# A change to a kernel

A Trainium2 kernel in raw Bass. Each change is traced through the code before it is run; then its result is given, and at the end why.

## The inputs

From the reference program:

~~~python
D_MODEL = 1024
BATCH = 1
SEQ = 256
DEPTH = 1
GRID_W = 64
CTX_LEN = 256
N_HEADS = 4
D_KEY = D_MODEL // 2
D_VAL = D_MODEL
HEAD_K = D_KEY // N_HEADS
HEAD_V = D_VAL // N_HEADS
DECAY_RANK = 16
DECAY_TAU = 16.0
CHUNK = 64
D_CONV = D_MODEL
CONV_W = 3
D_FF = ((-(-8 * D_MODEL // 3)) + 255) // 256 * 256
EPS = 1e-6
IN_SPLITS = (D_KEY, D_KEY, D_VAL, D_VAL, 2 * DECAY_RANK, D_CONV, D_CONV, D_CONV, D_MODEL, D_MODEL)
N_IN = sum(IN_SPLITS)
Q_BLOCK = 128
D_FF_2 = 2816
FFN_RES_WEIGHT = 0.5
ADA_SUBLAYERS = 3
ADA_WIDTH = ADA_SUBLAYERS * 3 * D_MODEL
MLA_HEADS = 8
MLA_Q_RANK = 256
MLA_KV_RANK = 128
MLA_NOPE = 64
MLA_ROPE = 32
MLA_V = 64
ROPE_THETA = 10000.0
CA_HEADS = 8
CA_HEAD_DIM = 64
CA_LEFT_CHUNKS = 8
CA_BAND = CA_LEFT_CHUNKS + 1
MAX_REL_DIST = 256
CA_WIDTH = CA_HEADS * CA_HEAD_DIM
MLA_OUT_WIDTH = MLA_HEADS * MLA_V
W_IN_COLS = MLA_Q_RANK + MLA_KV_RANK + MLA_ROPE + 3 * CA_WIDTH + 2 * D_MODEL
NEG_INF = -1e30
_drawn_inputs = setup_inputs
def setup_inputs(seed=0):
    out = dict(first_inputs(seed))
    for name, value in second_inputs(seed + 1).items():
        if name != "x":
            out[name + "_2"] = value
    return out
def setup_inputs(seed=0):
    import zlib
    import numpy as np
    out = dict(_drawn_inputs(seed))
    spreads = {}
    factors = {'ctx': 2.909,
     'c_ctx': 4.092,
     'b_ada': 4.261,
     'g_mix': 6.292,
     'w_dec_up': 3.168,
     'b_dec': 38.377,
     'g_head': 64.0,
     'g_ffn': 29.118,
     'g_final': 2.794,
     'mla_q_norm_2': 8.0,
     'mla_kv_norm_2': 3.252,
     'rel_bias_2': 4.617,
     'ffn2_norm_2': 3.999}
    for name, (base, spread) in spreads.items():
        noise = np.random.default_rng([zlib.crc32(name.encode()), seed]).standard_normal(out[name].shape)
        drawn = base * np.exp(spread * noise) if base else spread * noise
        out[name] = __import__('jax').numpy.asarray(drawn.astype(out[name].dtype))
    for name, factor in factors.items():
        out[name] = (out[name] * factor).astype(out[name].dtype)
    return out
~~~

## The kernel

This version passes the check below. Parts that the changes do not touch are left out, as marked.

~~~python
import math
from contextlib import ExitStack
import concourse.bass as bass
from concourse import mybir
F32 = mybir.dt.float32
F32R = mybir.dt.float32r
U32 = mybir.dt.uint32
I32 = mybir.dt.int32
ALU = mybir.AluOpType
ACT = mybir.ActivationFunctionType
AX = mybir.AxisListType
P = 128
D = 1024
T = 256
TT = T // P
KD = D // P
EPS = 1e-6
H1, HK, HV = 4, 128, 256
RANK = 16
# ... lines 20 to 24 left out
NOPE, ROPE, VD = 64, 32, 64
HR = ROPE // 2
QH = NOPE + ROPE
NEG = -1e30
QR, KVR = 256, 128
UC = 256
RING = 3
# ... lines 32 to 49 left out
    banks, held, before = [], {}, []
    for n, (kind, m) in enumerate(plan):
        if n == 0:
            b = [0]
        elif kind in DUAL:
            b = [4, 7] if n % 2 == 0 else [5, 6]
        elif kind in ("uq", "ukv"):
            b = [0, 1, 2, 3]
        elif kind in ("bra", "brb"):
# ... lines 59 to 71 left out
    for kind, _ in plan:
        if kind in DVE_EVACS:
# ... lines 74 to 92 left out
NADA1, NADAF, NADA2 = 16, 10, 12
# ... lines 94 to 102 left out
GATE_UNITS = [0, 12, 24, 36, 48]
NORM_UNITS = {2: (4, 8), 3: (16, 20), 4: (28, 32), 5: (40, 44)}
VEC = {"g_mix": 0, "g_ffn": 8, "ffn1_norm_2": 16, "mix_norm_2": 24, "ffn2_norm_2": 32,
       "b_dec": 40, "w_conv": 48, "mla_q_norm_2": 72, "mla_kv_norm_2": 74}
NVEC = 75
PARTIAL = {2: 0, 5: 2}
BROWS = 48 + 72
ADA2_STEP = [1, 3, 5, 7]
def build(nc, a, out):
    with ExitStack() as ctx:
        def sb(name, shape, dt=F32):
            return ctx.enter_context(nc.sbuf_tensor(name, shape, dt))
        def sem(name):
            return ctx.enter_context(nc.semaphore(name))
        X = sb("X", [P, TT, D])
        raw = [sb(f"raw{i}", [P, KD * UC]) for i in range(RING)]
        whi = [sb(f"whi{i}", [P, KD * UC], F32R) for i in range(RING)]
        wlo = [sb(f"wlo{i}", [P, KD * UC], F32R) for i in range(RING)]
        ada_raw = sb("ada_raw", [P, KD, UC])
# ... lines 122 to 125 left out
        KB = 256
        arena = sb("arena", [P, 87 * KB])
        ones = sb("ones", [P, P])
        twin = [ctx.enter_context(nc.psum_tensor(f"twin{i}", [P, 2, 512], F32)) for i in range(4)]
        bank = [twin[i // 2][:, i % 2, :] for i in range(8)]
        def at(kb, words):
            return arena[:, int(kb * KB):int(kb * KB) + words]
        def at3(kb, *shape):
            n = math.prod(shape)
            v = at(kb, n)
            if len(shape) == 2:
                return v.rearrange("p (a b) -> p a b", a=shape[0])
            if len(shape) == 3:
                return v.rearrange("p (a b c) -> p a b c", a=shape[0], b=shape[1])
            return v
        ident = at(85, P)
# ... lines 142 to 149 left out
        vec = cols(80)
        bcol = cols(BROWS)
        c3 = cols(KD, 3)
        shift = cols(2, KD)
        scale = cols(2, KD)
# ... lines 155 to 165 left out
        acc = at(0, 20 * UC)
        GR = at(20, D)
        ada0 = [at3(8 * j, KD, UC) for j in range(8)]
        ctxX = at3(64, TT, D)
# ... lines 170 to 176 stand in the diff
        sigb = at3(32, KD, T)
        qT1 = at3(40, H1, T)
        kT1 = at3(44, H1, T)
        siga = at3(40, KD, T)
        kTc = at3(48, H1, T)
        Eb = [at(52 + 2 * g, 512) for g in range(4)]
        Lb = [at(60 + 2 * g, 512) for g in range(4)]
# ... lines 184 to 186 left out
        scT = [at3(68 + 2 * x, TT, 2, P) for x in range(2)]
        later_S = [[at(kb, 512) for kb in kbs] for kbs in ((32, 34, 36), (38, 8, 10))]
        Mc, Ml = [at(81, 512), at(68, 512)], [at(83, 512), at(70, 512)]
        Xr = at3(52, TT, D)
        msk64 = at(72, 512)
# ... lines 192 to 198 stand in the diff
        cbS = [Xf[:, 0:512], at(77, 512)]
        ccS = [Xf[:, 512:1024], at(79, 512)]
        uS, yS = Xf[:, 1024:1536], Xf[:, 1536:2048]
        finrow = [at(52, D), at(56, D)]
        start_h = [[at(8 * q + 2 * s, 512).rearrange("p (k t) -> p k t", k=2) for q in range(4)] for s in range(2)]
# ... lines 204 to 222 left out
        U = at(72, 2048)
# ... lines 224 to 241 left out
        landed = [sem(f"landed{i}") for i in range(RING)]
        hi_ready = sem("hi_ready")
        lo_ready = sem("lo_ready")
        unit_used = sem("unit_used")
        act_evac = sem("act_evac")
# ... lines 247 to 249 left out
        pool_chain = sem("pool_chain")
# ... lines 251 to 253 left out
        ada_sum = sem("ada_sum")
# ... lines 255 to 259 left out
        dec_in = sem("dec_in")
        xr_in = sem("xr_in")
        u_in = sem("u_in")
# ... lines 263 to 269 stand in the diff
        vec_done = sem("vec_done")
        as_mm = sem("as_mm")
# ... lines 272 to 279 left out
        h_done = sem("h_done")
        h_dve = sem("h_dve")
        hhi_done = sem("hhi_done")
        hlo_done = sem("hlo_done")
        zd_mm = sem("zd_mm")
        z_abs = sem("z_abs")
        z_log = sem("z_log")
        z_min = sem("z_min")
# ... lines 288 to 290 left out
        eq_done = sem("eq_done")
        ek_done = sem("ek_done")
        ktc_tr = sem("ktc_tr")
# ... lines 294 to 368 left out
        def ring(u):
            return u % RING
# ... lines 371 to 422 left out
        def _(sp):
            def load_unit(u, kind, n):
# ... lines 425 to 431 stand in the diff
                sp.dma_start(ada_raw[:], ada_source(n)).then_inc(ada_landed, 16)
            def load_ffn(f):
# ... lines 434 to 437 left out
                def load(u, i, src, k):
                    sp.wait_ge(lo_ready, lin(3, i, u - RING + 1))
                    sp.dma_start(raw[ring(u)][:].rearrange("p (k w) -> p k w", k=k), src)\
                        .then_inc(landed[ring(u)], 16)
# ... lines 442 to 445 left out
                def step(i, m):
# ... lines 447 to 449 left out
                    if f < 2:
# ... lines 451 to 457 left out
                        sp.dma_start(ada_raw[:], w[:, :, piece(UC, i, c0 - UC * m, UC)]).then_inc(ada_landed, 16)
# ... lines 459 to 465 left out
            for s, name in enumerate(("c", "c_ctx", "c_2")):
                src = a[name] if name == "c_ctx" else a[name].rearrange("o n -> (o n)")
                sp.dma_start(craw[:, s, :], src.rearrange("(p k) -> p k", k=KD)).then_inc(c_in, 16)
            def load_start(j):
# ... lines 470 to 475 stand in the diff
                n = math.prod(v.shape) // P
                src = bass.AP(tensor=v.tensor, offset=0, ap=[[P, n], [1, P]])
                sp.dma_start(vrows[r0:r0 + n, :], src).then_inc(vec_in, 16)
# ... lines 479 to 490 stand in the diff
                    load_unit(u, kind, n)
                if (kind, n) == ("gla_out", 0):
# ... lines 493 to 515 left out
            sp.wait_ge(stored, 64)
        def hidden_part(v, m):
# ... lines 518 to 525 stand in the diff
            return 2 * n + q + 1 if q < 2 else 2 * q + n + 1
        def norm_bank(n, b):
# ... lines 528 to 544 left out
        def gla_pass(g):
            d, p = divmod(g, 2)
            return d, p, [c if d == 0 else NC - 1 - c for c in range(NC)]
        def middle_and_last(d):
            return (CH // 2 - 1, CH - 1) if d == 0 else (CH // 2, 0)
        def state(g, n):
            return Eb[g] if n == 0 else later_S[g % 2][n - 1]
        def kv_order(g, n):
# ... lines 553 to 558 stand in the diff
        def _(pool):
            n_chain = [0]
            def link(ins):
                n_chain[0] += 1
                ins.then_inc(pool_chain, 1)
                pool.wait_ge(pool_chain, n_chain[0])
# ... lines 565 to 613 left out
            def load_ada(n):
                if n:
# ... lines 616 to 621 stand in the diff
                dst = acc[:, UC * ada_pos(n):UC * ada_pos(n) + UC]
                pool.wait_ge(*ada_landing(n))
                v = ada_raw
                link(nc.gpsimd.tensor_tensor(v[:], v[:], c3[:, :, s:s + 1].to_broadcast([P, KD, UC]), ALU.mult))
# ... lines 626 to 631 stand in the diff
                                    pattern=[[-1, P]], channel_multiplier=1).then_inc(ident_done, 1)
            nc.gpsimd.memset(one, 1.0)
# ... lines 634 to 643 left out
                                         fill=0.0, base=-CH, pattern=[[0, CH]], channel_multiplier=1))
            link(nc.gpsimd.affine_select(out=causal[1][:, 0:CH], in_=causal[1][:, 0:CH], compare_op=ALU.is_ge,
# ... lines 646 to 668 stand in the diff
            gate_bias(1)
# ... lines 670 to 677 left out
            for j, w in ((0, QR), (1, KVR)):
                pool.wait_ge(act_evac, EV2[j][1])
# ... lines 680 to 689 left out
        def _(act):
            n_chain = [0]
            def link(ins):
                n_chain[0] += 1
                ins.then_inc(act_chain, 1)
# ... lines 695 to 707 stand in the diff
                    if n < 2:
                        act.wait_ge(x_in[n], 16)
                        run(wlo[1 + n][:, D * t:D * t + D], (ctxX if n == 0 else X)[:, t, :], ACT.Square,
# ... lines 711 to 732 left out
            def modulate(n):
                h, (hi, lo) = HF, norm_dest(n)
                act.wait_ge(as_done, n - 1)
                def affine(k, o):
                    return run(o[:, k, :], bank[norm_bank(n, k // 2)][:, k % 2 * T:k % 2 * T + T], ACT.Identity,
                               bias=shift[:, 0, k:k + 1], scale=scale[:, 0, k:k + 1])
# ... lines 739 to 746 left out
            def start_quarter(q):
                h, ks = start_h[1][q], slice(2 * q, 2 * q + 2)
                act.wait_ge(start_mod, q + 1)
                act.wait_ge(tr_done, start_turned(0, q))
                for m in range(2):
                    k = 2 * q + m
                    ins = run(h[:, m, :], bank[norm_bank(0, q)][:, T * m:T * m + T], ACT.Identity,
                              bias=shift[:, 1, k:k + 1], scale=scale[:, 1, k:k + 1])
                ins.then_inc(h_done, 1)
                act.wait_ge(h_done, q + 1)
                run(B_hi[:, ks, :], h).then_inc(hhi_done, 1)
                act.wait_ge(h_dve, q + 1)
                run(A_hi[:, ks, :], start_h[0][q]).then_inc(hhi_done, 1)
# ... lines 760 to 762 left out
            def evac1(u):
                kind, n = P1[u]
                eng, count = EV1[u]
                b = BANKS1[u]
                act.wait_ge(unit_used, u + 1)
# ... lines 768 to 774 stand in the diff
                elif kind == "v":
                    run(v_l[:, :, UC * n:UC * n + UC], b3[0])
                    run(v_c[:, :, UC * n:UC * n + UC], b3[1]).then_inc(act_evac, 1)
                elif kind == "q":
                    run(qT1[:, two, :], b3[0], scale=float(HK) ** -0.5).then_inc(act_evac, 1)
                elif kind in ("cb", "cc"):
                    if n >= 2:
                        act.wait_ge(v_done, n - 1)
                    run((cbS if kind == "cb" else ccS)[n % 2], bank[b[0]][:]).then_inc(act_evac, 1)
                elif kind == "conv_out":
                    run(yT[:, two, :], b3[0]).then_inc(act_evac, 1)
# ... lines 786 to 789 left out
                elif kind in ("ga", "gb"):
                    run((siga if kind == "ga" else sigb)[:, two, :], b3[0], ACT.Sigmoid).then_inc(act_evac, 1)
# ... lines 792 to 798 left out
            def conv_tap(n):
                act.wait_ge(dve_evac, EV1[P1.index(("ch", n))][1])
                for m in range(2):
# ... lines 802 to 816 stand in the diff
                    ins = run(v, v, ACT.Exp, scale=-1.0)
                link(ins)
                for v in (Eb[g], Lb[g], Eb[g + 1], Lb[g + 1]):
                    run(v, v, ACT.Ln, bias=1.0).then_inc(z_log, 1)
            def decays(g):
                d = g // 2
                act.wait_ge(scan_done, g + 1)
                R, E = pair3(Mc[g % 2]), pair3(Eb[g])
                lo, hi = slice(0, T - 1), slice(1, T)
                run(E[:, :, lo] if d == 0 else E[:, :, hi], R[:, :, hi] if d == 0 else R[:, :, lo], ACT.Exp,
                    scale=1.0 / 16).then_inc(ex_done, 1)
# ... lines 828 to 830 left out
                run(Lb[g], Ml[g % 2], ACT.Exp, scale=-1.0 / 16).then_inc(eq_done, 1)
# ... lines 832 to 834 left out
            def ctx_key_tokens(g):
                act.wait_ge(ktc_tr, g + 1)
                run(Eb[g], bank[g][:]).then_inc(ktc_sb, 1)
            def scale_state(g, n):
                d, p, order = gla_pass(g)
# ... lines 840 to 842 left out
                for h in range(2):
                    v = S[:, HV * h:HV * h + HV]
                    ins = run(v, v, scale=alpha[:, g, h, c:c + 1])
                ins.then_inc(s_scaled, 1)
# ... lines 847 to 859 stand in the diff
                    decays(3)
# ... lines 861 to 908 left out
            def second():
# ... lines 910 to 953 left out
                for n2 in range(N2):
# ... lines 955 to 970 left out
                    for half in range(2):
                        g = head_group(n2, half)
                        if g is not None:
                            act.wait_ge(qk_tr, g + 1)
                            dst = (qT2 if g < 4 else kT2)[0:QH, 2 * (g % 4):2 * (g % 4) + 2, :]
                            run(dst, bank[6 + g % 2][0:QH, :].rearrange("p (h t) -> p h t", h=2)).then_inc(qk_sb, 1)
                        slot = job_slot(n2, half)
                        if slot is not None and slot < NJ:
                            j = slot
                            kind, t, heads = JOBS[j]
                            K = P * (t + 1)
# ... lines 982 to 996 left out
                    if P2[n2] in (("bra", 0), ("bra", 1)):
                        v = (siga2, sigb2)[P2[n2][1]]
                        act.wait_ge(act_evac, EV2[n2 - 1][1] if n2 == P2.index(("bra", 0)) else EV2[n2 - 2][1])
# ... lines 1000 to 1005 left out
            def merge_high(kk, m):
                g = 2 * kk + m
                act.wait_ge(ot_tr, g + 1)
                k = 4 * kk + 2 * m
# ... lines 1010 to 1029 stand in the diff
                    split(u + 2)
                gla_front(u)
# ... lines 1032 to 1059 left out
        def _(pe):
            def mm(o, l, r, start, stop, **kw):
                return nc.tensor.matmul(o, l, r, start=start, stop=stop, **kw)
            def three(o, w, x, stat_w, first, last, **kw):
                (wh, wl), (xh, xl) = w, x
                for j, (p, q) in enumerate(((wh, xh), (wh, xl), (wl, xh))):
                    l, r = (p, q) if stat_w else (q, p)
                    ins = mm(o, l, r, first and j == 0, last and j == 2, **kw)
                return ins
# ... lines 1069 to 1092 left out
            A, B = (A_hi, A_lo), (B_hi, B_lo)
# ... lines 1094 to 1111 left out
            def gate(r):
                g0 = GATE_UNITS[r]
                pe.wait_ge(*ada_done(g0 + 3))
# ... lines 1115 to 1119 left out
            def shift_and_scale(n, b):
                pe.wait_ge(*ada_done(NORM_UNITS[n][1] + 3))
                for x in range(2):
                    for k in range(KD):
                        c = UC * ada_pos(NORM_UNITS[n][x]) + P * k
                        ins = mm(bank[b][:, KD * x + k:KD * x + k + 1], acc[:, c:c + P], one, True, True)
                ins.then_inc(as_mm, 1)
            def wait_banks(u, before, ev):
# ... lines 1128 to 1147 stand in the diff
                    for h in range(2):
                        c = P * (2 * t + h)
                        ins = nc.tensor.transpose(bank[g][:, c:c + P], src[:, h, P * t:P * t + P], ident)
                ins.then_inc(done, 1)
            def ctx_state(g):
                d, p, order = gla_pass(g)
# ... lines 1154 to 1162 left out
            def chunk_state(g, n):
                d, p, order = gla_pass(g)
# ... lines 1165 to 1179 left out
            def scores(g):
                d, p, order = gla_pass(g)
# ... lines 1182 to 1184 left out
                for h in range(2):
                    for c in range(NC):
                        for x in range(2):
                            js = CH * c + CH // 2 * x
                            i0, ni = (CH * c, CH) if x == d else (js, CH // 2)
                            r0, c0 = js % P, P * (2 * (c // 2) + h) + i0 % P
# ... lines 1191 to 1193 left out
            def inside_chunks(g):
                d, p, order = gla_pass(g)
# ... lines 1196 to 1201 left out
            def between_chunks(g):
                d, p, order = gla_pass(g)
                q3 = pair3(Qb[g])
                pe.wait_ge(s_scaled, kv_order(g, 2))
                for t in range(TT):
                    for h in range(2):
                        for c in (2 * t, 2 * t + 1):
                            S = state(g, order.index(c))
                            off = CH * (c % 2)
                            ins = mm(bank[2 * t + p][off:off + CH, HV * h:HV * h + HV],
                                     q3[:, h, CH * c:CH * c + CH], S[:, HV * h:HV * h + HV], False, True,
                                     skip_group_check=True)
                ins.then_inc(ox_mm, 1)
# ... lines 1215 to 1224 stand in the diff
                        turn_keys(g, Eb[g], ktc_tr)
                if (u, half) == (U_V + 3, 1):
                    for g in range(4):
                        pe.wait_ge(ktc_sb, g + 1)
                        turn_keys(g, Lb[g], kt_tr)
                slot = 2 * (u - U_Q) + half
                if slot in (0, 1):
                    pe.wait_ge(act_evac, EV1[U_Q - 1][1])
# ... lines 1233 to 1315 left out
            def second():
                def job(slot):
                    if slot < NJ:
                        kind, t, heads = JOBS[slot]
                        K = P * (t + 1)
# ... lines 1321 to 1421 left out
            def after_half(n2, half, job, out_group):
# ... lines 1423 to 1434 left out
                if g is not None:
                    if g < 4:
                        pe.wait_ge(rope_done, 1)
                    else:
                        pe.wait_ge(rope_done, 2)
                        pe.wait_ge(act_evac, EV2[P2.index(("ukv", 0))][1])
# ... lines 1441 to 1452 left out
                if slot is not None:
                    if slot == 0:
                        pe.wait_ge(qk_sb, 8)
                        pe.wait_ge(act_evac, EV2[P2.index(("ukv", 0))][1])
# ... lines 1457 to 1474 stand in the diff
                    pe.wait_ge(xn_done, 2 * n + t + 1)
                    for q in quarters:
                        if q >= 2:
                            pe.wait_ge((h_done, h_dve)[n], q - 1)
                        for m in range(2):
                            k = 2 * q + m
                            c = T * m + P * t
                            ins = nc.tensor.transpose(bank[norm_bank(n, q)][:, c:c + P], src[:, t, P * k:P * k + P],
# ... lines 1483 to 1499 stand in the diff
                if q == 0:
                    pe.wait_ge(lo_ready, 2)
# ... lines 1502 to 1507 stand in the diff
                                               k == 0 and half == 0, None, False)
# ... lines 1509 to 1540 stand in the diff
                if u < 2:
                    continue
# ... lines 1543 to 1545 left out
                pe.wait_ge(lo_ready, u + 1)
# ... lines 1547 to 1549 left out
                if kind in first and n == 0:
                    first_product(u, bank[b[0]], x, 2, kind in TOKEN_MAJOR, *first[kind]).then_inc(unit_used, 1)
                    continue
                for half in range(2):
# ... lines 1554 to 1558 left out
                    if half:
                        ins.then_inc(unit_used, 1)
# ... lines 1561 to 1582 left out
        def _(dve):
            n_chain = [0]
            def link(ins):
                n_chain[0] += 1
                ins.then_inc(dve_chain, 1)
                dve.wait_ge(dve_chain, n_chain[0])
            def tt(o, x, y, op):
                return nc.vector.tensor_tensor(o, x, y, op)
            def ts(o, x, s1, s2, op0, op1=ALU.bypass):
                if s2 is None:
                    return nc.vector.tensor_scalar(o, x, s1, None, op0)
                return nc.vector.tensor_scalar(o, x, s1, s2, op0, op1)
            def stt(o, x, sc, y, op0, op1):
# ... lines 1596 to 1606 stand in the diff
                dve.wait_ge(arrived, lin(16, i, count))
                for k in range(KD):
                    if k:
                        dve.wait_ge(ada_mac, lin(KD, i, KD * ada_order(n) + k))
                        ins = stt(dst, ada_raw[:, k, :], c3[:, k, s:s + 1], dst, ALU.mult, ALU.add)
# ... lines 1612 to 1628 left out
            def norm(n):
                src, dst = (ctxX if n == 0 else xg if n == 3 else X), norm_source(n)
                for t in range(TT):
# ... lines 1632 to 1647 stand in the diff
            def start_quarter(q):
                ks = slice(2 * q, 2 * q + 2)
                start_columns(q)
                dve.wait_ge(start_mod, q + 1)
                dve.wait_ge(tr_done, start_turned(1, q))
                for m in range(2):
                    k = 2 * q + m
                    ins = ts(start_h[0][q][:, m, :], bank[norm_bank(1, q)][:, T * m:T * m + T],
                             scale[:, 0, k:k + 1], shift[:, 0, k:k + 1], ALU.mult, ALU.add)
                ins.then_inc(h_dve, 1)
                for s, (hi, lo) in ((1, (B_hi, B_lo)), (0, (A_hi, A_lo))):
                    dve.wait_ge(hhi_done, 2 * q + (1 if s else 2))
                    rest(lo[:, ks, :], start_h[s][q], hi[:, ks, :]).then_inc(hlo_done, 2)
# ... lines 1661 to 1663 left out
            def norm_low(n):
                h, (hi, lo) = HF, norm_dest(n)
                def own(k):
                    dve.wait_ge(tr_done, 4 * n + k // 2 + 1)
                    affine(n, k).then_inc(h_dve, 1)
# ... lines 1669 to 1746 left out
            def residual(u, n, b, count, old):
# ... lines 1748 to 1754 left out
                dve.wait_ge(dve_evac, count)
# ... lines 1756 to 1758 left out
            def last_residual(u, b, old):
# ... lines 1760 to 1762 left out
                dve.wait_ge(x_part, 2 if old is Xr else 5)
                for t in range(TT):
                    if t == 0:
                        dve.wait_ge(half_out, 1 if old is Xr else 2)
                    else:
                        dve.wait_ge(unit_used, u + 1)
                    ins = tt(T3[:, t, :], bank[1 if t else b][:, 0:UC], GR[:, cs], ALU.mult)
                    if t:
                        ins.then_inc(dve_evac, 1)
                        dve.wait_ge(dve_evac, EV1[u][1] if old is Xr else EV2[u - BASE_P2][1])
# ... lines 1773 to 1795 stand in the diff
                for h in range(2):
# ... lines 1797 to 1799 left out
                    else:
                        ins = nc.vector.tensor_tensor_scan(R3[:, h, :], ones256, E3[:, h, :], 0.0,
# ... lines 1802 to 1808 stand in the diff
                    link(nc.vector.tensor_tensor_scan(L, msk64, M, 0.0, ALU.mult, ALU.add))
                else:
                    link(nc.vector.tensor_tensor_scan(L[:, ::-1], msk64, M[:, ::-1], 0.0, ALU.mult, ALU.add))
                mid, last = middle_and_last(d)
                B3, D3 = (v.rearrange("p (c j) -> p c j", j=CH) for v in (L, M))
# ... lines 1814 to 1818 left out
            def decayed_keys(g):
                d, p = divmod(g, 2)
                dve.wait_ge(act_evac, EV1[U_K + p][1])
# ... lines 1822 to 1826 left out
                dve.wait_ge(eq_done, g + 1)
                tt(pair3(Lb[g]), pair3(Lb[g]), kT1[:, 2 * p:2 * p + 2, :], ALU.mult).then_inc(ek_done, 1)
# ... lines 1829 to 1832 left out
            def first_state(g):
                d, p, order = gla_pass(g)
# ... lines 1835 to 1858 left out
                    .then_inc(sc_ready, 1)
# ... lines 1860 to 1871 stand in the diff
                    for g in range(4):
# ... lines 1873 to 1968 left out
            def second():
# ... lines 1970 to 2074 left out
                for n2 in range(N2):
# ... lines 2076 to 2108 left out
                        adapt(n, 0, acc[:, UC * ada_pos(n):UC * ada_pos(n) + UC], ADA[n][0])
                    if P2[n2] == ("out2", 0):
# ... lines 2111 to 2126 stand in the diff
                gla_step(2 * (u - 1 - U_Q) + 1)
                if u:
                    split(u + 2)
# ... lines 2130 to 2188 left out
~~~

## The check

Each version is built for the chip and then run in the instruction-level simulator with its race detector on. The run must end, and the outputs must be finite and agree with the reference within bounds. A version can fail by a data race, a semaphore race, a deadlock, NaN or inf, wrong values, a read of memory that it has not written, or a refusal by the build. The simulator fills memory that was never written with NaN and refuses most reads of bytes that still belong to an earlier tile.

## Change 1, to the kernel above

~~~diff
--- before.py
+++ after.py
@@ -170,7 +170,11 @@
         craw = at3(81, 3, KD)
         vrows = at(82, P)
         brows = at(82.5, P)
-        ddT = arena[0:2 * RANK, 20 * KB:22 * KB].rearrange("p (s t) -> p s t", s=2)
+        dd_out = at(20, P)
+        ada_flat = ada_raw[:, :, :].rearrange("p k n -> p (k n)")
+        c_wide = ada_flat[:, 0:KD * 32].rearrange("p (k s) -> p k s", k=KD)
+        start_rows = [ada_flat[:, 256 + P * q:384 + P * q] for q in range(4)]
+        dd_w = ada_flat[:, 768:768 + KD * P].rearrange("p (k w) -> p k w", k=KD)
         v_l = at3(24, TT, D)
         on = v_l
         v_c = at3(32, TT, D)
@@ -192,7 +196,7 @@
         ones256 = at(74, 256)
         causal = [at(75, P), at(75.5, P)]
         ghb = at(76, HV)
-        wdec = arena[0:2 * RANK, 77 * KB:81 * KB].rearrange("p (d n) -> p d n", d=2)
+        wdec = at3(77, 2, 512)
         T0, T1 = at(81, 512), at(83, 512)
         yT = X[:, :, :].rearrange("p t d -> p (t d)").rearrange("p (k t) -> p k t", k=KD)
         Xf = X[:, :, :].rearrange("p t d -> p (t d)")
@@ -263,7 +267,10 @@
         pos_in = sem("pos_in")
         gr_in = sem("gr_in")
         ident_done = sem("ident_done")
+        start_mm = sem("start_mm")
+        start_row = sem("start_row")
         start_cols = sem("start_cols")
+        c_zero = sem("c_zero")
         start_mod = sem("start_mod")
         consts = sem("consts")
         vec_tr = sem("vec_tr")
@@ -425,7 +432,7 @@
                 src, k, w = unit_source(kind, n)
                 if u >= RING:
                     sp.wait_ge(lo_ready, u - RING + 1)
-                dst = raw[ring(u)][:, 0:k * w].rearrange("p (k w) -> p k w", k=k)
+                dst = dd_w if kind == "dd" else raw[ring(u)][:, 0:k * w].rearrange("p (k w) -> p k w", k=k)
                 sp.dma_start(dst, src).then_inc(landed[ring(u)], 16)
             def load_ada(n):
                 sp.wait_ge(*ada_done(n - 1))
@@ -470,6 +477,7 @@
                 sp.dma_start(ada0[j], a["w_ada"][0].rearrange("(p k) n -> p k n", k=KD)[:, :, UC * j:UC * j + UC])\
                     .then_inc(start_ada[j], 16)
             load_start(0)
+            load_start(4)
             sp.dma_start(ctxX, a["ctx"].rearrange(tok, p=P)).then_inc(x_in[0], 16)
             for name, r0 in VEC.items():
                 v = a[name]
@@ -479,12 +487,10 @@
             for name, r0, n in (("b_ada", 0, 48), ("b_ada_2", 48, 72)):
                 src = bass.AP(tensor=a[name].tensor, offset=0, ap=[[P, n], [1, P]])
                 sp.dma_start(brows[r0:r0 + n, :], src).then_inc(vec_in, 16)
-            load_start(4)
             sp.dma_start(X[:], a["x"].rearrange(tok, p=P)).then_inc(x_in[1], 16)
-            load_start(1)
             load_unit(0, *P1[0])
             load_unit(1, *P1[1])
-            for j in (5, 2, 6, 3, 7):
+            for j in (1, 5, 2, 6, 3, 7):
                 load_start(j)
             for u, (kind, n) in enumerate(P1):
                 if u >= 2:
@@ -518,8 +524,6 @@
             return v[:, 2 * (m % 3):2 * (m % 3) + 2, :].rearrange("p a b -> p (a b)")
         def norm_source(n):
             return ctxX if n == 0 else X[:] if n == 1 else XN
-        def dd_part(v):
-            return v[:, 0:KD * P].rearrange("p (k w) -> p k w", k=KD)[:, :, 0:2 * RANK]
         def norm_dest(n):
             return (B_hi, B_lo) if n == 0 else (A_hi, A_lo)
         def start_turned(n, q):
@@ -553,6 +557,11 @@
             return 6 * (g // 2) + 2 * n + g % 2 + 1
         def q_order(g):
             return 2 * (g % 2) + g // 2 + 1
+        def token_halves(v):
+            return v.rearrange("p (t c) -> p t c", t=2)
+        def decay_part(g, s, h):
+            o = T * (g % 2) + P * h
+            return twin[s][:, :, o:o + P]
         def pair3(v):
             return v.rearrange("p (h t) -> p h t", h=2)
         @block.gpsimd
@@ -616,6 +625,7 @@
                     pool.wait_ge(*ada_done(n - 1))
                 else:
                     pool.wait_ge(start_cols, 4)
+                    pool.wait_ge(unit_used, 1)
                 pool.dma_start(ada_raw[:], ada_source(n)).then_inc(ada_landed_p, 16)
             def adapt(n):
                 s = 0 if ADA[n][0] == 0 else 2
@@ -626,6 +636,7 @@
                 link(nc.gpsimd.tensor_tensor(v[:, 0:4, :], v[:, 0:4, :], v[:, 4:8, :], ALU.add))
                 link(nc.gpsimd.tensor_tensor(v[:, 0:2, :], v[:, 0:2, :], v[:, 2:4, :], ALU.add))
                 nc.gpsimd.tensor_tensor(dst, v[:, 0, :], v[:, 1, :], ALU.add).then_inc(ada_sum, 1)
+            nc.gpsimd.memset(ada_flat[:, 0:KD * 32], 0.0).then_inc(c_zero, 1)
             nc.gpsimd.memset(mhalf, -0.5)
             link(nc.gpsimd.memset(ident, 0.0))
             nc.gpsimd.affine_select(out=ident, in_=ident, compare_op=ALU.not_equal, fill=1.0, base=0,
@@ -646,23 +657,25 @@
                                          fill=0.0, base=CH - 1, pattern=[[0, CH]], channel_multiplier=-1))
             nc.gpsimd.memset(msk64.rearrange("p (c j) -> p c j", j=CH)[:, :, 0:1], 0.0).then_inc(consts, 1)
             pool.dma_start(ghb, a["g_head"][0].partition_broadcast(P)).then_inc(gh_in, 16)
-            for d in range(2):
-                pool.dma_start(wdec[RANK * d:RANK * d + RANK, d, :], a["w_dec_up"][0, d]).then_inc(dec_in, 16)
+            for i in range(4):
+                for d in range(2):
+                    r0 = 2 * RANK * i + RANK * d
+                    pool.dma_start(wdec[r0:r0 + RANK, d, :], a["w_dec_up"][0, d]).then_inc(dec_in, 16)
             norm(0)
             norm(1)
             load_ada(0)
-            pool.wait_ge(hlo_done, 16)
-            for n in range(8):
+            pool.wait_ge(ktc_tr, 4)
+            for n in range(9):
                 adapt(n)
                 load_ada(n + 1)
             for t in range(TT):
                 pool.wait_ge(osq_done, t + 1)
                 root(orstd[:, 4 * t:4 * t + 4], oss[:, 4 * t:4 * t + 4], HV).then_inc(orstd_done, 1)
-            for n in range(8, NADA1):
+            for n in range(9, NADA1):
                 adapt(n)
                 if n + 1 < NADA1:
                     load_ada(n + 1)
-                if n == 8:
+                if n == 9:
                     pool.wait_ge(on_done, 8)
                     gate_bias(0)
             split_norm(2)
@@ -695,13 +708,13 @@
                 act.wait_ge(act_chain, n_chain[0])
             def run(o, i, f=ACT.Copy, **kw):
                 return nc.scalar.activation(o, i, f, **kw)
-            def split(u, i=0):
+            def split(u, i=0, count=1):
                 if isinstance(i, int) and u + 3 * i >= UNITS:
                     return
                 act.wait_ge(landed[ring(u)], landings(u, i))
                 if not isinstance(i, int) or u + 3 * i >= RING:
                     act.wait_ge(unit_used, lin(3, i, u - RING + 1))
-                run(whi[ring(u)][:], raw[ring(u)][:]).then_inc(hi_ready, 1)
+                run(whi[ring(u)][:], raw[ring(u)][:]).then_inc(hi_ready, count)
             def squares(n):
                 for t in range(TT):
                     c = 2 * n + t
@@ -768,7 +781,7 @@
                 two = slice(2 * n, 2 * n + 2)
                 b3 = [bank[x][:].rearrange("p (m t) -> p m t", m=2) for x in b]
                 if kind == "dd":
-                    run(ddT, b3[0][0:2 * RANK]).then_inc(act_evac, 1)
+                    run(dd_out, bank[0][:, 0:P]).then_inc(act_evac, 1)
                 elif kind == "k":
                     run(kT1[:, two, :], b3[0])
                     run(kTc[:, two, :], b3[1]).then_inc(act_evac, 1)
@@ -802,15 +815,16 @@
                     c = VEC["w_conv"] + KD + 2 * n + m
                     ins = run(yS[:, T * m:T * m + T], uS[:, T * m:T * m + T], scale=vec[:, c:c + 1])
                 ins.then_inc(tap_done, 1)
-            def log_decays(g):
-                d, p, order = gla_pass(g)
-                for s, E in ((0, Eb[g]), (1, Lb[g])):
-                    act.wait_ge(zd_mm, 2 * g + s + 1)
-                    for h in range(2):
-                        col = VEC["b_dec"] + H1 * d + 2 * p + h
-                        ins = run(E[:, T * h:T * h + T], bank[2 * (g % 2) + s][:, T * h:T * h + T], ACT.Abs,
-                                  bias=vec[:, col:col + 1])
-                    ins.then_inc(z_abs, 1)
+            def log_decays(g0):
+                act.wait_ge(zd_mm, 2 * g0 + 4)
+                for s in range(2):
+                    for g in (g0, g0 + 1):
+                        d, p, order = gla_pass(g)
+                        E = pair3(Eb[g] if s == 0 else Lb[g])
+                        for h in range(2):
+                            col = VEC["b_dec"] + H1 * d + 2 * p + h
+                            ins = run(token_halves(E[:, h, :]), decay_part(g, s, h), ACT.Abs, bias=vec[:, col:col + 1])
+                        ins.then_inc(z_abs, 1)
             def soft_part(g):
                 act.wait_ge(z_abs, 2 * g + 4)
                 for v in (Eb[g], Lb[g], Eb[g + 1], Lb[g + 1]):
@@ -847,13 +861,11 @@
             def gla_front(u):
                 if u == U_K:
                     log_decays(0)
-                    log_decays(1)
                     soft_part(0)
                 if u == U_K + 1:
                     decays(0)
                     decays(1)
                     log_decays(2)
-                    log_decays(3)
                     soft_part(2)
                 if u == U_V:
                     decays(2)
@@ -1010,20 +1022,20 @@
                 b = bank[6] if kk == 0 else bank[m]
                 run(B_hi[:, k:k + 2, :], b[:].rearrange("p (m t) -> p m t", m=2)).then_inc(ohi_done, 1)
             act.wait_ge(c_in, 48)
+            act.wait_ge(c_zero, 1)
+            run(c_wide[:, :, 0:2].rearrange("p k s -> p s k"), craw[:, 0:2, :], ACT.Silu)
             run(c3.rearrange("p k s -> p s k"), craw, ACT.Silu).then_inc(c_silu, 1)
             act.wait_ge(vec_tr, 1)
             run(vec[:, 0:NVEC], bank[6][:, 0:NVEC])
             run(bcol, bank[6][:, P:P + BROWS]).then_inc(vec_done, 1)
             squares(0)
             squares(1)
-            act.wait_ge(landed[0], 16)
-            run(dd_part(whi[0]), dd_part(raw[0])).then_inc(hi_ready, 1)
             start_quarter(0)
-            split(1)
+            split(1, count=2)
             start_quarter(1)
             start_quarter(2)
+            start_quarter(3)
             split(2)
-            start_quarter(3)
             for u in range(N1):
                 if u:
                     evac1(u - 1)
@@ -1128,20 +1140,21 @@
                 for v in before:
                     eng, count = ev[v]
                     pe.wait_ge(evac_sem[eng], count)
-            def decay_products(g):
-                d, p, order = gla_pass(g)
-                if g == 0:
-                    pe.wait_ge(dec_in, 32)
+            def decay_products(g0):
+                if g0 == 0:
+                    pe.wait_ge(dec_in, 128)
                     pe.wait_ge(consts, 1)
                     pe.wait_ge(act_evac, EV1[0][1])
-                if g >= 2:
-                    pe.wait_ge(z_min, 2 * (g - 2) + 2)
-                for s in range(2):
+                else:
+                    pe.wait_ge(z_min, 2 * g0)
+                for g in (g0, g0 + 1):
+                    d, p, order = gla_pass(g)
                     for h in range(2):
-                        c = HK * (2 * p + h)
-                        ins = mm(bank[2 * (g % 2) + s][:, T * h:T * h + T], wdec[:, d, c:c + HK], ddT[:, 1 - s, :],
-                                 True, True)
-                    ins.then_inc(zd_mm, 1)
+                        for i in range(4):
+                            r, c = slice(32 * i, 32 * i + 32), HK * (2 * p + h)
+                            o = T * (g % 2) + P * h
+                            ins = mm(bank[i][:, o:o + P], wdec[r, d, c:c + HK], dd_out[r, :], True, True)
+                ins.then_inc(zd_mm, 4)
             def turn_keys(g, src, done):
                 src = pair3(src)
                 for t in range(TT):
@@ -1215,10 +1228,8 @@
             def gla(u, half):
                 if (u, half) == (U_K, 0):
                     decay_products(0)
-                    decay_products(1)
                 if (u, half) == (U_K + 1, 0):
                     decay_products(2)
-                    decay_products(3)
                 if (u, half) == (U_V + 3, 0):
                     pe.wait_ge(ek_done, 4)
                     for g in range(4):
@@ -1457,18 +1468,20 @@
                     job(slot)
                     if slot in (13, 14):
                         out_group(0, slot - 13)
-            def start_columns(j):
-                x, q = divmod(j, 4)
-                if q and x == 0:
+            def start_modulation(q):
+                if q:
                     pe.wait_ge(start_mod, q)
-                pe.wait_ge(start_ada[j], 16)
-                for m in range(2):
-                    c = 2 * (KD * x + 2 * q + m)
-                    for k in range(KD):
-                        ins = mm(bank[3][:, c:c + 2], ada0[j][:, k, P * m:P * m + P], c3[:, k, 0:2],
-                                 k == 0, k == KD - 1)
-                if x:
-                    ins.then_inc(start_cols, 1)
+                pe.wait_ge(start_ada[q], 16)
+                pe.wait_ge(start_ada[4 + q], 16)
+                for k in range(KD):
+                    for i in range(4):
+                        x, m = divmod(i, 2)
+                        ins = mm(bank[3][32 * i:32 * i + 32, 0:P], c_wide[:, k, :],
+                                 ada0[4 * x + q][:, k, P * m:P * m + P], k == 0, k == KD - 1)
+                ins.then_inc(start_mm, 1)
+            def turn_rows(q):
+                pe.wait_ge(start_row, q + 1)
+                nc.tensor.transpose(bank[3][:, T:T + P], start_rows[q], ident).then_inc(start_cols, 1)
             def start_turn(n, *quarters):
                 src = norm_source(n)
                 for t in range(TT):
@@ -1483,17 +1496,18 @@
                                                       ident)
                         if t == TT - 1:
                             ins.then_inc(tr_done, 1)
-            def decay_part(q):
-                wh, wl = dd_part(whi[0]), dd_part(wlo[0])
+            def decay_quarter(q):
                 if q == 0:
-                    pe.wait_ge(lo_ready, 1)
+                    pe.wait_ge(landed[0], 16)
                     pe.wait_ge(vec_done, 1)
-                for s, x in ((1, B), (0, A)):
-                    pe.wait_ge(hlo_done, 4 * q + (2 if s else 4))
-                    for k in (2 * q, 2 * q + 1):
-                        ins = three(bank[0][0:2 * RANK, T * s:T * s + T], (wh[:, k, :], wl[:, k, :]),
-                                    (x[0][:, k, :], x[1][:, k, :]), True, k == 0 and s == 1, k == KD - 1,
-                                    skip_group_check=True)
+                pe.wait_ge(h_done, q + 1)
+                pe.wait_ge(h_dve, q + 1)
+                for m in range(2):
+                    k = 2 * q + m
+                    for i in range(4):
+                        x, th = 1 - i // 2, i % 2
+                        ins = mm(bank[0][32 * i:32 * i + 32, 0:P], dd_w[:, k, 0:2 * RANK],
+                                 start_h[x][q][:, m, P * th:P * th + P], k == 0, k == KD - 1)
                 if q == 3:
                     ins.then_inc(unit_used, 1)
             def key_part(q):
@@ -1502,6 +1516,7 @@
                     pe.wait_ge(vec_done, 1)
                 b = BANKS1[1]
                 for x, o in ((B, bank[b[1]]), (A, bank[b[0]])):
+                    pe.wait_ge(hlo_done, 4 * q + (2 if x is B else 4))
                     for half in range(2):
                         for k in (2 * q, 2 * q + 1):
                             ins = step_product(1, o[:, T * half:T * half + T], x, half, False, k,
@@ -1509,32 +1524,32 @@
                 if q == 3:
                     ins.then_inc(unit_used, 1)
             pe.wait_ge(c_silu, 1)
-            start_columns(0)
+            start_modulation(0)
             pe.wait_ge(ident_done, 1)
             pe.wait_ge(vec_in, 16 * (len(VEC) + 2))
             nc.tensor.transpose(bank[6][:, 0:NVEC], vrows[0:NVEC, :], ident[0:NVEC, 0:NVEC])
             nc.tensor.transpose(bank[6][:, P:P + BROWS], brows[0:BROWS, :], ident[0:BROWS, 0:BROWS])\
                 .then_inc(vec_tr, 1)
-            start_columns(4)
+            turn_rows(0)
             start_turn(0, 0, 1)
-            start_columns(1)
             start_turn(1, 0, 1)
-            decay_part(0)
-            start_columns(5)
+            start_modulation(1)
+            decay_quarter(0)
+            turn_rows(1)
             key_part(0)
-            start_columns(2)
             start_turn(0, 2)
             start_turn(1, 2)
-            decay_part(1)
-            start_columns(6)
+            start_modulation(2)
+            decay_quarter(1)
+            turn_rows(2)
             key_part(1)
-            start_columns(3)
             start_turn(0, 3)
             start_turn(1, 3)
-            start_columns(7)
-            decay_part(2)
+            start_modulation(3)
+            decay_quarter(2)
+            turn_rows(3)
             key_part(2)
-            decay_part(3)
+            decay_quarter(3)
             key_part(3)
             gla(U_K, 0)
             for u, (kind, n) in enumerate(P1):
@@ -1596,11 +1611,11 @@
                 return nc.vector.scalar_tensor_tensor(out=o, in0=x, scalar=sc, in1=y, op0=op0, op1=op1)
             def rest(o, x, hi):
                 return tt(o, x, hi.bitcast(F32), ALU.subtract)
-            def split(u, i=0):
+            def split(u, i=0, count=1):
                 if isinstance(i, int) and u + 3 * i >= UNITS:
                     return
                 dve.wait_ge(hi_ready, lin(3, i, u + 1))
-                rest(wlo[ring(u)][:], raw[ring(u)][:], whi[ring(u)][:]).then_inc(lo_ready, 1)
+                rest(wlo[ring(u)][:], raw[ring(u)][:], whi[ring(u)][:]).then_inc(lo_ready, count)
             def adapt(n, i, dst, blk):
                 s = 0 if blk == 0 else 2
                 arrived, count = ada_landing(n)
@@ -1632,16 +1647,21 @@
                     c = 2 * n + t
                     dve.wait_ge(rstd_done, c + 1)
                     ts(dst[:, t, :], src[:, t, :], rstd[:, c:c + 1], None, ALU.mult).then_inc(xn_done, 1)
+            def start_copy(q):
+                dve.wait_ge(start_mm, q + 1)
+                nc.vector.tensor_copy(start_rows[q], bank[3][:, 0:P]).then_inc(start_row, 1)
             def start_columns(q):
                 k = slice(2 * q, 2 * q + 2)
-                v = bank[3][:, 0:32].rearrange("p (x k s) -> p x s k", x=2, s=2)
+                v = bank[3][:, T:T + P].rearrange("p (x k s) -> p x s k", x=2, k=2)[:, :, 0:2, :]
                 both = [P, 2, 2]
+                if q:
+                    start_copy(q)
                 dve.wait_ge(start_cols, q + 1)
                 if q == 0:
                     dve.wait_ge(vec_done, 1)
-                tt(shift[:, :, k], v[:, 0, :, k], bcol[:, 2 * q:2 * q + 2].unsqueeze(1).to_broadcast(both), ALU.add)
+                tt(shift[:, :, k], v[:, 0], bcol[:, 2 * q:2 * q + 2].unsqueeze(1).to_broadcast(both), ALU.add)
                 c = KD + 2 * q
-                link(tt(scale[:, :, k], v[:, 1, :, k], bcol[:, c:c + 2].unsqueeze(1).to_broadcast(both), ALU.add))
+                link(tt(scale[:, :, k], v[:, 1], bcol[:, c:c + 2].unsqueeze(1).to_broadcast(both), ALU.add))
                 g = VEC["g_mix"] + 2 * q
                 stt(scale[:, :, k], scale[:, :, k], 1.0, vec[:, g:g + 2].unsqueeze(1).to_broadcast(both),
                     ALU.add, ALU.mult).then_inc(start_mod, 1)
@@ -1773,23 +1793,25 @@
                     else:
                         link(ins)
                     tt(X[:, t, cs], old[:, t, cs], T3[:, t, :], ALU.add).then_inc(x_ready, 1)
-            def log_decays(g):
-                d, p, order = gla_pass(g)
-                if g >= 2:
-                    dve.wait_ge(eq_done, g - 1)
-                for s, M in ((0, Mc[g % 2]), (1, Ml[g % 2])):
-                    dve.wait_ge(z_abs, 2 * g + s + 1)
-                    for h in range(2):
-                        col = VEC["b_dec"] + H1 * d + 2 * p + h
-                        ins = ts(M[:, T * h:T * h + T], bank[2 * (g % 2) + s][:, T * h:T * h + T],
-                                 vec[:, col:col + 1], 0.0, ALU.add, ALU.min)
-                    ins.then_inc(z_min, 1)
+            def log_decays(g0):
+                for s in range(2):
+                    dve.wait_ge(z_abs, 2 * g0 + 2 * s + 2)
+                    for g in (g0, g0 + 1):
+                        d, p, order = gla_pass(g)
+                        if g >= 2 and s == 0:
+                            dve.wait_ge(eq_done, g - 1)
+                        M = pair3(Mc[g % 2] if s == 0 else Ml[g % 2])
+                        for h in range(2):
+                            col = VEC["b_dec"] + H1 * d + 2 * p + h
+                            ins = ts(token_halves(M[:, h, :]), decay_part(g, s, h), vec[:, col:col + 1], 0.0,
+                                     ALU.add, ALU.min)
+                        ins.then_inc(z_min, 1)
             def sums(g):
                 d = g // 2
                 M, E = Mc[g % 2], Eb[g]
                 if g == 0:
                     dve.wait_ge(consts, 1)
-                dve.wait_ge(z_min, 2 * g + 1)
+                dve.wait_ge(z_min, 4 * (g // 2) + g % 2 + 1)
                 dve.wait_ge(z_log, 2 * g + 1)
                 link(tt(E, M, E, ALU.subtract))
                 E3, R3 = pair3(E), pair3(M)
@@ -1802,7 +1824,7 @@
                                                            ALU.mult, ALU.add)
                 ins.then_inc(scan_done, 1)
                 M, L = Ml[g % 2], Lb[g]
-                dve.wait_ge(z_min, 2 * g + 2)
+                dve.wait_ge(z_min, 4 * (g // 2) + g % 2 + 3)
                 dve.wait_ge(z_log, 2 * g + 2)
                 link(tt(M, M, L, ALU.subtract))
                 if d == 0:
@@ -1860,12 +1882,10 @@
             def gla_front(u):
                 if u == U_K:
                     log_decays(0)
-                    log_decays(1)
                     sums(0)
                     sums(1)
                 if u == U_K + 1:
                     log_decays(2)
-                    log_decays(3)
                     sums(2)
                     sums(3)
                 if u == U_V:
@@ -2111,16 +2131,15 @@
                         gate_row(3)
                         dve.wait_ge(gr_done, 4)
                 evac2(N2 - 1)
+            start_copy(0)
             norm(0)
             norm(1)
-            dve.wait_ge(hi_ready, 1)
-            rest(dd_part(wlo[0]), dd_part(raw[0]), dd_part(whi[0])).then_inc(lo_ready, 1)
             start_quarter(0)
-            split(1)
+            split(1, count=2)
             start_quarter(1)
             start_quarter(2)
+            start_quarter(3)
             split(2)
-            start_quarter(3)
             for u in range(N1):
                 if u:
                     evac1(u - 1)
~~~

### Trace

1. The hunks, in order.
   - Views: `ddT` becomes `dd_out = at(20, P)`. `ada_raw` gains `c_wide`, `start_rows` and `dd_w`. `wdec` grows to 128 partitions.
   - Semaphores: `start_mm`, `start_row` and `c_zero` are added.
   - SP: the "dd" unit lands in `dd_w`, and the `load_start` order moves.
   - Helpers: `token_halves` and `decay_part` replace `dd_part`.
   - Pool: `load_ada(0)` also waits `unit_used`; a memset sets `c_zero`; there are eight `wdec` DMAs; the wait is `ktc_tr` 4; the first adapt loop is `range(9)`.
   - ACT: `split` gains `count`; the `dd` split is removed; `dd_out` is evacuated; `log_decays` goes by pairs; `c_wide` gets Silu.
   - PE: row-tiled `decay_products`; `start_modulation`, `turn_rows`, `decay_quarter`; an `hlo_done` wait in `key_part`; a new start order.
   - DVE: `split` count, `start_copy`, new column views, paired `log_decays`, new `z_min` counts.

2. Layout inside `ada_raw` (8*256 = 2048 words). `c_wide` takes 0..256, `start_rows` 256..768 and `dd_w` 768..1792, so they are disjoint. Pool zeroes 0..256 and sets `c_zero`. ACT waits for that, writes columns 0:2, and the following Silu raises `c_silu`, on which PE waits. All 32 columns are therefore written before PE reads them. Pool's `load_ada(0)` overwrites `ada_raw` after `start_cols` 4 (transposes done) and `unit_used` 1 (`decay_quarter(3)` done). Closed.

3. Modulation. For k = 0..7 and i = 0..3, `bank[3][32 * i:32 * i + 32, 0:P]` takes one quadrant per i. Could the interleaved starts clear each other? The Trainium skill's PSUM page states that `first_mm` clears a bank only over the quadrants written, so the four groups are independent. `start_copy` reads all 128 rows, all written, since unused rows are products with zero. The transpose goes to columns 256..384. DVE's view splits 128 into x=2, k=2, s=32 and takes s 0:2, matching row 32*(2x+m)+s. `start_modulation(q)` waits `start_mod` q, after DVE's reads. The first trip has `start_mm` 1, `start_row` 1, `start_cols` 1; the last has 4 of each. Consistent.

4. Decay products. `decay_quarter` puts i = 0,1 on `start_h[1]` (context) and i = 2,3 on `start_h[0]`, token half i%2. `decay_products` sends row tile i to bank i, one bank per row tile, which obeys the rule on row tiles. Columns `o` are 0, 128, 256, 384. `decay_part(g, s, h)` reads `twin[s]`, banks 2s and 2s+1, so s = 0 is context, as before. `zd_mm` reaches 4, then 8; ACT waits 4 and 8. `z_abs` order is (s0,g0),(s0,g0+1),(s1,g0),(s1,g0+1); DVE waits 2 then 4, so it reads `twin[0]` while ACT may be in `twin[1]`: different banks. PE's second pair waits `z_min` 4. `sums` waits 1,2 for Mc and 3,4 for Ml, then 5,6 and 7,8. These counts close.

5. Overlays. `start_h[s][q]` lies in `ada0[q]` and is written after `start_mod` q+1, hence after `start_modulation(q)`. `dd_out` at KB 20 lies in `ada0[2]` and is written after `unit_used` 1. Banks 1 to 3 are free for decays because `decay_quarter(3)` waits `h_done` 4 and `h_dve` 4. `dec_in` gets 8*16 = 128. Each row group of `wdec` has 16 loaded rows and 16 that need zeros; the clearing lines are left out.

6. The removed `dd` split. Formerly ACT ran `act.wait_ge(landed[0], 16)` before `hi_ready` 1, and DVE's `lo_ready` 1 followed. So `lo_ready` >= 1 meant that unit 0's DMA had landed. Now `split(1, count=2)` raises `hi_ready` 0 to 2 and `lo_ready` 0 to 2. Its only landing wait is `landed[ring(1)]` = `landed[1]`.

7. Who increments `landed[0]`? Unit 0 (`dd`) does, and so does unit 3, since `ring(3)` = 0. Unit 3's issue is gated by `sp.wait_ge(lo_ready, u - RING + 1)`, that is `lo_ready` >= 1, now met by `split(1)`. The new waiter is PE, in `decay_quarter(0)`: `pe.wait_ge(landed[0], 16)`. Does anything order unit 0's landing, or PE's wait, before unit 3's DMA?

8. Tracing that chain. DVE `split(1)` follows DVE `start_quarter(0)` and ACT `split(1)`. ACT `start_quarter(0)` waits `start_mod` 1, `tr_done` 1, `h_done` 1, `h_dve` 1. DVE's waits `start_mod` 1, `tr_done` 3 and `hhi_done`. The `tr_done` counts come from `start_turn(0, 0, 1)` and `start_turn(1, 0, 1)`, both issued by PE before `start_modulation(1)` and `decay_quarter(0)`. None requires PE to pass `landed[0]` >= 16, and no printed line on SP, ACT or DVE waits for it earlier.

9. Could SP's queue order supply it? Unit 0 is issued before unit 1, and `split(1)` waits for unit 1. The Trainium skill's DMA page says that completion is not FIFO per issuing engine, that two DMAs through one engine are unordered, and that two DMAs in flight on one semaphore can fill each other's count. Unit 1's landing therefore may not prove unit 0's. If it does not, unit 3 may be issued with `dd` still in flight, and increments of either can meet PE's wait for 16. The reads of `dd_w` would then be unguarded too. This stays open.

10. Pool loop. `range(9)` moves `adapt(8)` ahead of the `osq_done` waits. `later_S[1]` includes `at(8, 512)`, inside `acc` (KB 0..20). If `ada_pos(8)` is 8, `adapt(8)` writes KB 8, ordered only after `ktc_tr` 4, which precedes the state work. `ada_pos` is left out, so this is a second, conditional suspicion of a data race. `load_ada(9)` follows in sequence and Pool waits on nothing new, so no cycle appears there.

11. Start order. PE `turn_rows(1)` needs `start_row` 2, which DVE raises after `split(1)`. That split needs `landed[1]` and ACT's `start_quarter(0)`, both independent of later PE work. No cycle shows.

12. Weighing. The arithmetic, bank use and paired counts hold. The earliest open fault is `landed[0]`: the removed wait was what kept unit 3's increment behind unit 0's. It occurs in the start phase and depends only on printed lines; the `adapt(8)` overlap comes later and rests on an unseen mapping. The forecast is a semaphore race, the main uncertainty being whether the simulator treats one DMA queue as ordered.

Verdict before the run: it fails with a semaphore race (chance of passing: 27 in 100).

### Result

The version failed with a data race.

~~~text
RaceCondition: Single-core race (core 0)
WRITE(arena) without proper synchronization with prior op READ(arena) which is PE instruction #1368, but this WRITE is only synchronized with PE instructions through #774.
Prior Instruction I-3825 :  PE Matmult out=[dt.float32@twin0_set+66048:[[1024, 64], [1, 256]]] in=[dt.float32@arena_set+2048:[[22272, 128], [1, 256]], dt.float32@arena_set+4672:[[22272, 128], [1, 64]]] start_tensor_calc=False stop_tensor_calc=True tile_size=(128, 64) tile_position=(0, 64) 
Current Instruction I-753 :  PL TensorTensor wait:S[pool_chain]>=37 out=[dt.float32@arena_set+2048:[[22272, 128], [1, 256]]] in=[dt.float32@ada_raw_set:[[2048, 128], [1, 256]], dt.float32@ada_raw_set+256:[[2048, 128], [1, 256]]] op=AluOpType.add  update:S[ada_sum]++1
~~~

## Trying a fix

Step 10 found this: offset 2048 is KB 8, where `adapt(8)` writes `acc` over `later_S[1]`'s `at(8, 512)`, which PE #1368 reads; `ktc_tr` covers PE only through #774. `range(9)` set it off. A repair must put `adapt(8)` behind `osq_done` again.

~~~diff
--- before.py
+++ after.py
@@ -666,5 +666,5 @@
             load_ada(0)
             pool.wait_ge(ktc_tr, 4)
-            for n in range(9):
+            for n in range(8):
                 adapt(n)
                 load_ada(n + 1)
@@ -672,9 +672,9 @@
                 pool.wait_ge(osq_done, t + 1)
                 root(orstd[:, 4 * t:4 * t + 4], oss[:, 4 * t:4 * t + 4], HV).then_inc(orstd_done, 1)
-            for n in range(9, NADA1):
+            for n in range(8, NADA1):
                 adapt(n)
                 if n + 1 < NADA1:
                     load_ada(n + 1)
-                if n == 9:
+                if n == 8:
                     pool.wait_ge(on_done, 8)
                     gate_bias(0)
~~~

`adapt(8)` and its write to KB 8 again follow both `osq_done` waits, as in the version that passed; likely those waits cover PE's reads of the states. The tile sequence stays 0 to 15 and `gate_bias(0)` regains its place, so no new cycle is expected. The earlier `adapt` calls drew no report. The remaining risk is a hidden later fault, or `landed[0]`, which steps 7 to 9 leave open and this patch does not touch. Chance of passing: 82 in 100.

The patched version passed the check.

The run confirms that the old boundary removes the reported race; no chip ran the patched version. That `osq_done` covers PE's reads rests on left-out lines. It cures the fault and gives up `adapt(8)` and `load_ada(9)` running ahead of those waits. The statement above that a repair must use `osq_done` is too strict: any wait that covers PE's reads of the state would do. One such place, which was not run, is a wait on `ox_mm` for all four passes before `adapt(8)`. The hunk back to `n == 8` only moves the `on_done` wait and `gate_bias(0)`; no run tested that hunk alone.

## Why change 1 failed

A write into a shared buffer has to be ordered after the last reader of whatever else lies at those bytes. The rule comes from the overlay of `acc` on the scan states. Before the change the first loop stopped at slot 7, so the two `pool.wait_ge(osq_done, t + 1)` stood between the key turns and the next slot. A chip could be harmed too: the Trainium skill's overview calls unsynchronized access to one memory a real hazard, and an early add could replace a state that is still needed.

The trace in hindsight. Step 10 met the fault and left it unfollowed, as conditional on `ada_pos`, and step 12 then ranked it below `landed[0]`.

What was not traced is the reader: `state(g, order.index(c))` in `between_chunks`, and the purpose of the old loop, which stopped exactly before the `osq_done` waits. `acc = at(0, 20 * UC)` lies over KB 0 to 20, and the old boundary matches the state at KB 8, so the printed code pointed at slot 8, the ninth.

Steps 6 to 9 argue that `split(1, count=2)` releases `load_unit` 3 without a wait on `landed[0]`. The forecast of a reported semaphore race was wrong: the patched version has these lines and the check raised nothing. Whether the chip is safe there is not settled.

To carry over. When a loop that fills slots of a shared buffer runs one more trip before a wait, find what else lives at that slot's address and check that the waits left in front cover its last reader.
